# A change to a kernel

A Trainium2 kernel in Tile. Each change is traced through the code before it is run; then its result is given, and at the end why.

## The inputs

From the reference program:

~~~python
D_MODEL = 1024
BATCH = 1
SEQ = 1024
DEPTH = 1
GRID_W = 64
CTX_LEN = 256
NA_HEADS = 8
NA_DH = 64
NA_W = NA_HEADS * NA_DH
NA_KH = 8
NA_KW = 16
GDN_HEADS = 4
GDN_DK = 128
GDN_DV = 128
GDN_W = GDN_HEADS * GDN_DV
GDN_QKV_W = 2 * GDN_HEADS * GDN_DK + GDN_W
GDN_CHUNK = 64
CONV_K = 5
ROPE_AXIS_DIM = GDN_DK // 2
ROPE_BASE = 10000.0
EPS = 1e-6
MIX_W = NA_W + GDN_W
IN_WIDTHS = (NA_W, NA_W, NA_W, NA_W, GDN_QKV_W, GDN_W, 2 * GDN_HEADS, 2 * GDN_HEADS)
IN_DIM = sum(IN_WIDTHS)
IN_SPLITS = tuple(int(s) for s in np.cumsum(IN_WIDTHS)[:-1])
kernel_name = 'hybrid_natten_gdn_diffusion_block'
_drawn_inputs = setup_inputs
def setup_inputs(seed: int = 0) -> dict:
    key = jax.random.key(seed)
    ks = jax.random.split(key, 16)
    f32 = jnp.float32
    nrm = lambda kk, shape, s: jax.random.normal(kk, shape, f32) * s
    x = nrm(ks[0], (BATCH, SEQ, D_MODEL), 1.0)
    c = nrm(ks[1], (BATCH, D_MODEL), 1.0)
    ctx = nrm(ks[2], (BATCH, CTX_LEN, D_MODEL), 1.0)
    c_ctx = nrm(ks[3], (D_MODEL,), 1.0)
    w_ada = nrm(ks[4], (DEPTH, D_MODEL, 3 * D_MODEL), 0.5 * D_MODEL ** -0.5)
    b_ada = nrm(ks[5], (DEPTH, 3 * D_MODEL), 0.01)
    g_pre = 1.0 + nrm(ks[6], (DEPTH, D_MODEL), 0.02)
    g_post = 1.0 + nrm(ks[7], (DEPTH, D_MODEL), 0.02)
    w_in = nrm(ks[8], (DEPTH, D_MODEL, IN_DIM), D_MODEL ** -0.5)
    conv_w = nrm(ks[9], (DEPTH, CONV_K, GDN_QKV_W), CONV_K ** -0.5)
    rpb = nrm(ks[10], (DEPTH, NA_HEADS, 2 * NA_KH - 1, 2 * NA_KW - 1), 0.1)
    A_log = jnp.log(jax.random.uniform(ks[11], (DEPTH, 2, GDN_HEADS), f32, 1.0, 16.0))
    dt = jnp.exp(jax.random.uniform(ks[12], (DEPTH, 2, GDN_HEADS), f32,
                                    math.log(1e-3), math.log(1e-1)))
    dt_bias = dt + jnp.log(-jnp.expm1(-dt))
    gdn_norm_w = 1.0 + nrm(ks[13], (DEPTH, GDN_DV), 0.02)
    w_out = nrm(ks[14], (DEPTH, MIX_W, D_MODEL), MIX_W ** -0.5)
    return {'x': x, 'c': c, 'ctx': ctx, 'c_ctx': c_ctx, 'w_ada': w_ada, 'b_ada': b_ada,
            'g_pre': g_pre, 'g_post': g_post, 'w_in': w_in, 'conv_w': conv_w, 'rpb': rpb,
            'A_log': A_log, 'dt_bias': dt_bias, 'gdn_norm_w': gdn_norm_w, 'w_out': w_out}
def setup_inputs(seed=0):
    import zlib
    import numpy as np
    out = dict(_drawn_inputs(seed))
    spreads = {}
    factors = {'b_ada': 4.821, 'g_pre': 6.551, 'g_post': 8.0, 'rpb': 8.0, 'gdn_norm_w': 8.0}
    for name, (base, spread) in spreads.items():
        noise = np.random.default_rng([zlib.crc32(name.encode()), seed]).standard_normal(out[name].shape)
        drawn = base * np.exp(spread * noise) if base else spread * noise
        out[name] = jnp.asarray(drawn.astype(out[name].dtype))
    for name, factor in factors.items():
        out[name] = (out[name] * factor).astype(out[name].dtype)
    return out
~~~

## The kernel

This version passes the check below. Parts that the changes do not touch are left out, as marked.

~~~python
import math
from contextlib import ExitStack
import ml_dtypes
import numpy as np
import concourse.bass as bass
import concourse.tile as tile
from concourse import mybir
from concourse._compat import with_exitstack
F32 = mybir.dt.float32
F32R = mybir.dt.float32r
I32 = mybir.dt.int32
AF = mybir.ActivationFunctionType
# ... lines 13 to 16 left out
P = 128
D = 1024
# ... lines 19 to 135 left out
class K:
# ... lines 137 to 159 left out
    def setup(self, ctx):
        tc, nc, I = self.tc, self.nc, self.I
        self.cp = ctx.enter_context(tc.tile_pool(name="cp", bufs=1, side="left"))
        self.dp = ctx.enter_context(tc.tile_pool(name="dp", bufs=1, space=DRAM))
# ... lines 164 to 178 left out
    def phase0(self):
# ... lines 180 to 185 left out
        np_, vp, ps = self.np, self.vp, self.ps
# ... lines 187 to 189 left out
        with tc.tile_pool(name="p0", bufs=1, side="right", reuse_waits="tile") as p0:
            nc = self.nc = InOrder(self)
            g0, g1 = [2, 3, 4, 5], [6, 7, 8, 9]
            at = lambda nm, tag, b: ps.tile([P, 512], F32, name=nm, tag=tag, bufs=b)
# ... lines 194 to 300 left out
            def run(g, n):
                for _ in range(n):
                    next(g, None)
# ... lines 304 to 324 left out
            rbt = lambda nm: p0.tile([P, 512], F32, name=f"rb{nm}", tag="rb", bufs=2)
# ... lines 326 to 382 left out
            def load_rows(src, nm, ss, tag, bufs):
                for i in range(src.shape[0] // P):
                    x = p0.tile([P, D], F32, name=f"xr{nm}{i}", tag=tag, bufs=bufs)
                    chain(x, src[i * P:i * P + P, :])
                    nc.scalar.activation(x, x, AF.Square, accum_out=ss[:, i:i + 1])
            def load_t(src, nm, tag, bufs, kk):
                r = []
                for k in range(0, KC, kk):
                    w = p0.tile([P, kk, D // kk], F32, name=f"xt{nm}{k}", tag=tag, bufs=bufs)
# ... lines 392 to 414 left out
            for g in gates:
                next(g)
# ... lines 417 to 446 left out
        self.load(
            bass.AP(gd.tensor, gd.offset, [[SKEW + 1, 16], [16 * SKEW + 31, 8], [1, RPB_LEN]]),
            bass.AP(f.tensor, 0, [[0, 16], [0, 8], [1, RPB_LEN]]))
        self.gate = None
    def res_gate(self, cv, ps, q):
        nc, I = self.nc, self.I
        n = 256 * q
        st = lambda nm: self.wp.tile([P, 512], F32, name=nm, tag="st", bufs=4)
# ... lines 455 to 461 left out
        for k, w in enumerate(wts):
# ... lines 463 to 475 left out
    def load_w(self, pool, c0, n, tag, bufs=(3, 4, 4), halves=2, load=None, ks=None, dst=None, later=None):
# ... lines 477 to 497 left out
    def mm_chan(self, ps, w, hh, hl, t0, n, perm=False, ks=range(KC), first=True):
# ... lines 499 to 511 left out
    def mm_tok(self, ps, w, c0, n, xsel, ks=range(KC)):
# ... lines 513 to 545 left out
    def mm_qk(self, ps, w, i, gr, ks=range(KC), half=None):
# ... lines 547 to 559 left out
                         ks=ks)
    def qk_out(self, p, i, gr, src):
        nc = self.nc
        n, scale, c0 = 512 if gr < 2 else CT, 1.0 if i else 0.125, S * i + 512 * gr
        src, rows = src[:, :n], slice(P * p, P * p + P)
        hi, lo = (self.wp.tile([P, 512], F32R, name=f"s{c}_{'qk'[i]}{p}{gr}", tag="st", bufs=4)[:, :n] for c in "hl")
        kv = lambda v, o: v.rearrange(f"p (n {o}) -> p n c r", r=4, c=64) if i and gr < 2 else v
        nc.scalar.activation(kv(hi, "c r"), kv(src, "r c"), AF.Copy, scale=scale)
        if i:
            nc.vector.tensor_tensor(kv(lo, "c r"), kv(src, "r c"), kv(hi, "c r").bitcast(F32), ALU.subtract)
        else:
            nc.vector.scalar_tensor_tensor(lo, src, scale, hi.bitcast(F32), ALU.mult, ALU.subtract)
        nc.sync.dma_start(self.qk_dram[0, rows, c0:c0 + n], hi.bitcast(F32))
        nc.sync.dma_start(self.qk_dram[1, rows, c0:c0 + n], lo.bitcast(F32))
    def na_proj(self, ap, ps, pairs):
        for p in pairs:
            for i in range(2):
                w = self.load_w(self.wp, 512 * i + P * p, P, f"n{'qk'[i]}{p}")
                for gr in (2, 0, 1)[1 - i:]:
                    pq = ps.tile([P, 512], F32, name=f"p{'qk'[i]}{p}_{gr}", tag="pj", bufs=3)
                    self.mm_qk(pq, w, i, gr)
                    self.qk_out(p, i, gr, pq)
                    yield
            yield from self.gate_proj(ap, ps, p, 1536 + P * p)
    def gate_proj(self, ap, ps, j, c0, w=None):
        nc = self.nc
        w = w or self.load_w(self.wp, c0, P, f"gz{j}")
        for gr in range(2):
            pz = ps.tile([P, 512], F32, name=f"pz{j}_{gr}", tag="pj", bufs=3)
            self.mm_chan(pz, w, self.hh, self.hl, 512 * gr, 512)
            z = self.wp.tile([P, 512], F32, name=f"st_z{j}{gr}", tag="st", bufs=4)
            nc.scalar.activation(z, pz, AF.Tanh, scale=0.5)
            nc.vector.scalar_tensor_tensor(z, z, 1.0, pz, ALU.add, ALU.mult)
            nc.sync.dma_start(self.z_dram[P * j:P * j + P, 512 * gr:512 * gr + 512], z)
            yield
    def na_load(self, na, p):
        nc = self.nc
        if p % 2 == 0:
            na = self.pf
        qk = []
        for hh in range(2):
            r0 = P * p + 64 * hh
            kk = na.tile([P, S + CT], F32, name=f"kk{p}_{hh}", tag=f"kk{hh}")
            for i in range(2):
                self.load(kk[64 * i:64 * i + 64], self.qk_dram[i, r0:r0 + 64, S:])
            qs = []
            for i, c in enumerate("hl"):
                q = na.tile([P, S], F32, name=f"q{c}{p}_{hh}", tag=f"q{c}{hh}")
                for j in range(2):
                    self.load(q[64 * j:64 * j + 64], self.qk_dram[i, r0:r0 + 64, :S])
                qs.append(q)
            qk.append((tuple(q.bitcast(F32R) for q in qs), kk.bitcast(F32R)))
        gd = self.g_dram[:, :]
        gts = []
        for hh in range(2):
            gt = na.tile([P, GW], F32, name=f"gt{p}_{hh}", tag=f"gt{hh}")
            base = RPB_FRONT + (2 * p + hh) * 465 + 3 * 31 + 7
            self.load(gt, bass.AP(gd.tensor, gd.offset + base, [[SKEW, P], [1, GW]]))
            gts.append(gt)
        vv = na.tile([P, 2 * S], F32, name=f"vv{p}", tag="vv").rearrange("p (t n d) -> p t n d", t=4, n=4)
        vd = self.v_dram.rearrange("n c r d -> (c r) n d")
        for ct in range(4):
            c0, n = 4 * KCOL0[ct], 4 * NCOLS[ct]
            self.load(vv[:n, ct], vd[c0:c0 + n, :, P * p:P * p + P])
        return qk, gts, vv
    def pe(self, r):
        if self.last_pe:
            self.order(r, self.last_pe)
        self.last_pe = r.ins.name
    def na_attn(self, na, ps):
        nc = self.nc
        def load(p):
            qk, gts, vv = self.na_pairs.pop(p) if p in self.na_pairs else self.na_load(na, p)
            self.na_first = self.na_first or self.last_load
            self.na_last = self.last_load
            return qk, gts, vv
# ... lines 636 to 641 stand in the diff
        pairs, zs = {0: load(0)}, {}
        for rt in range(2):
            load_z(0, rt)
        units = [(p, rt, ct) for p in range(4) for rt in range(2) for ct in range(4)]
        sums, po, rb, turned, scores = {}, {}, {}, {}, {}
        row = lambda p, rt: zs[p, rt].rearrange("p (a t c) -> p a t c", a=8, t=4)
        def values(j):
            p, rt, ct = units[j]
            if ct == 0:
                po[p, rt] = ps.tile([P, 4, P], F32, name=f"po{p}_{rt}", tag="po", bufs=1)
            self.na_values(p, rt, ct, pairs[p][2], [turned.pop((j, hh)) for hh in range(2)], po[p, rt])
            if ct < 3:
                return
            nc.vector.tensor_tensor(row(p, rt), po[p, rt].rearrange("p t (a c) -> p a t c", a=8), row(p, rt), ALU.mult)
            rs = self.nw.tile([P, 8], F32, name=f"rs{p}_{rt}", tag="rs", bufs=2)
            nc.vector.reciprocal(rs, sums[p, rt].rearrange("p a b -> p (a b)"))
            rb[j] = self.nw.tile([P, 640], F32, name=f"rb{p}_{rt}", tag="pt", bufs=3)[:, :512].rearrange(
                "p (a b) -> p a b", a=8)
            nc.gpsimd.tensor_scalar(rb[j], bc(rs.unsqueeze(2), [P, 8, 64]), 0.5, None, ALU.mult)
        def end(j):
            p, rt, _ = units[j]
            pt = ps.tile([P, 512], F32, name=f"prt{p}_{rt}", tag="po", bufs=1)
            for ct in range(4):
                self.pe(nc.tensor.transpose(pt[:, ct * P:(ct + 1) * P],
                                            rb[j][:, 2 * ct:2 * ct + 2, :].rearrange("p a b -> p (a b)"), self.ident))
            nc.vector.tensor_tensor(row(p, rt), pt.rearrange("p (t a c) -> p a t c", t=4, a=8), row(p, rt), ALU.mult)
            if p < 3:
                self.load(self.m_dram[P * p:P * p + P, 512 * rt:512 * rt + 512], zs[p, rt])
                load_z(p + 1, rt)
            else:
                self.split_m(3, zs[p, rt], 512 * rt)
            if rt == 0:
                return
            if p == 2:
                self.clock += 4
                w = [self.pf.tile([P, n], F32, name=f"early_{t}", tag=t)[:, :D]
                     for t, n in (("qh0", S), ("ql0", S), ("qh1", S), ("ql1", S), ("kk0", S + CT), ("kk1", S + CT))]
                self.split_w(W_ORDER[0], *w[:2])
                self.split_w(W_ORDER[1], *w[2:4])
                self.ms[0] = tuple(v.bitcast(F32R) for v in w[4:])
                self.split_later(self.m_dram[0:P, :], *w[4:])
                self.clock -= 4
        for i in range(2 * len(units) + 3):
            if i < 2 * len(units):
                j, hh = divmod(i, 2)
                p, rt, ct = units[j]
                if (ct, hh) == (0, 0):
                    sums[p, rt] = self.nw.tile([P, 4, 2], F32, name=f"sums{p}_{rt}", tag="sums", bufs=2)
                scores[i] = self.na_scores(ps, p, rt, ct, hh, pairs[p], sums[p, rt])
                if p < 3 and (rt, ct, hh) == (0, 2, 0):
                    self.gate = self.scan_loads
                    pairs[p + 1] = load(p + 1)
                    self.gate = None
            if i >= 3 and i % 2:
                values((i - 3) // 2)
            yield
            if 1 <= i <= 2 * len(units):
                turned[divmod(i - 1, 2)] = self.na_turn(ps, *scores.pop(i - 1))
            if i >= 4 and i % 8 == 2:
                end((i - 4) // 2)
            self.split_piece(1, 2)
            yield
    def split_w(self, k, hi, lo):
        self.wo[k] = (hi.bitcast(F32R), lo.bitcast(F32R))
        self.split_later(self.I["w_out"][k * P:(k + 1) * P, :], hi, lo)
    def split_later(self, src, hi, lo):
        self.pieces.extend((src[:, o:o + 512], hi[:, o:o + 512], lo[:, o:o + 512]) for o in (0, 512))
        self.load_pieces()
    def load_pieces(self):
        while self.pieces and len(self.staged) < 2:
            src, hi, lo = self.pieces.pop(0)
            self.nraw += 1
            raw = self.g3.tile([P, 512], F32, name=f"raw{self.nraw}", tag="wor", bufs=2)
            self.load(raw, src, self.na_last)
            self.staged.append((self.clock, raw, hi, lo))
    def split_piece(self, n=1, wait=0):
        nc = self.nc
        self.clock += 1
        for _ in range(n):
            if not self.staged or self.clock - self.staged[0][0] < wait:
                return
            _, raw, hi, lo = self.staged.pop(0)
            self.order(nc.scalar.copy(hi.bitcast(F32R), raw), self.last_exp)
            nc.gpsimd.tensor_tensor(lo.bitcast(F32R), raw, hi, ALU.subtract)
            self.load_pieces()
    def split_m(self, k, z, o=0):
        nc = self.nc
        if k not in self.ms:
            if k == 3:
                w = self.g3.tile([P, 18, P], F32, name=f"m{k}", tag="kq", bufs=2).rearrange("p t c -> p (t c)")
                w = w[:, :D], w[:, D:2 * D]
            else:
                w = [self.g3.tile([P, 10, P], F32, name=f"m{c}{k}", tag="kt", bufs=2).rearrange("p t c -> p (t c)")[:, :D]
                     for c in "hl"]
            self.ms[k] = tuple(v.bitcast(F32R) for v in w)
        hi, lo = (v[:, o:o + z.shape[1]] for v in self.ms[k])
        nc.scalar.copy(hi, z)
        nc.vector.tensor_tensor(lo, z, hi.bitcast(F32), ALU.subtract)
    def na_scores(self, ps, p, rt, ct, hh, pair, sums):
        nc = self.nc
        u = 4 * rt + ct
        nco = NCOLS[ct]
        n, m = 12 * nco, 4 * nco
        mo = MOFF[(rt, CTYPE[ct])]
        gt = pair[1][hh]
        gv = bass.AP(gt.tensor, gt[:, (4 * (1 - rt)) * 31 + GCOL0[ct]:].offset,
                     [list(gt.ap[0]), [4 * 31, 3], [1, nco], [31, 4]])
        if ct != 2:
            self.gm[hh] = self.gms[self.gmi % 3]
            self.gmi += 1
            r = nc.gpsimd.tensor_tensor(self.gm[hh][:, 384 - n:384].rearrange("p (n c r) -> p n c r", c=nco, r=4), gv,
                                    self.mk[:, mo:mo + n].rearrange("p (n c r) -> p n c r", c=nco, r=4), ALU.add)
            self.last_gm = r.ins.name
        gm = self.gm[hh]
        sc = ps.tile([P, 1024], F32, name=f"sc{p}_{u}_{hh}", tag="sc", bufs=1)
        pl, pc = sc[:, :512], sc[:, 512:768]
        qs, kk = pair[0][hh]
        for i, a in enumerate(qs):
            self.pe(nc.tensor.matmul(pc, a[:, u * P:(u + 1) * P], kk[:, S:S + CT], start=(i == 0), stop=(i == 1)))
        kv = kk[:, 256 * rt:256 * rt + 768].rearrange("p (n f) -> p n f", f=256)[:, :, 4 * KCOL0[ct]:4 * KCOL0[ct] + m]
        for i, a in enumerate(qs):
            self.pe(nc.tensor.matmul(pl[:, 512 - n:].rearrange("p (n f) -> p n f", f=m), a[:, u * P:(u + 1) * P], kv,
                                     start=(i == 0), stop=(i == 1)))
        nm = self.nw.tile([P, 1], F32, name=f"nm{p}_{u}_{hh}", tag="nm", bufs=4)
        pt = self.nw.tile([P, 640], F32, name=f"pt{p}_{u}_{hh}", tag="pt", bufs=3)
        nc.vector.tensor_tensor_reduce(pt[:, 384 - n:], sc[:, 512 - n:768], gm[:, 384 - n:], -1.0, 3.0e38, ALU.add, ALU.min, nm)
# ... lines 768 to 785 stand in the diff
        nc = self.nc
        m = 4 * NCOLS[ct]
        for cc in range(2):
            for hh in (1, 0):
                hb = 64 * hh
                self.pe(nc.tensor.matmul(po[hb:hb + 64, ct, :], self.vcx[:, cc, P * p + hb:P * p + hb + 64],
                                         turned[hh][1][:, cc, :], start=(cc == 0), stop=False, tile_position=(0, hb)))
        for rc in range(3):
            for hh in (1, 0):
                hb = 64 * hh
                self.pe(nc.tensor.matmul(po[hb:hb + 64, ct, :], vv[:m, ct, rt + rc, hb:hb + 64],
                                         turned[hh][0][:m, rc * P:(rc + 1) * P],
                                         start=False, stop=(rc == 2), tile_position=(0, hb)))
    def phase2(self):
        tc, nc, I = self.tc, self.nc, self.I
        ps = self.ps
        with tc.tile_pool(name="cv", bufs=1, side="right", reuse_waits="tile") as cv:
            self.yd = {}
            rope = cv.tile([P, 1536], F32, name="rope")
            nc.sync.dma_start(rope, I["rope"])
            self.ssq = self.cp.tile([P, 4, 8], F32, name="ssq")
            self.fill, self.ready = self.projections(cv), []
            kq, conv, toks = {}, {}, {}
            def step(h, c):
                if c in "QKV":
                    i = "QKV".index(c)
                    conv[c] = self.conv(cv, ps, 4 * i + h, f"{'qkv'[i]}{h}", i > 0)
                elif c == "p":
                    next(self.fill)
                elif c == "G":
                    self.gate_prep(cv, ps)
                elif c == "F":
                    self.delta_front(cv, ps, h, kq[h])
                elif c == "R":
                    self.res_gate(cv, ps, h)
                elif c == "T":
                    toks[h] = self.qk_tok(cv, ps, h, conv["Q"], conv["K"], rope)
                elif c == "B":
                    kq[h] = self.qk_back(cv, ps, h, toks[h])
                else:
                    for t0 in (0, 2, 6):
                        n = 2 if t0 == 0 else 4
                        pt = ps.tile([P, 4, P], F32, name=f"vtp{h}_{t0}", tag="tb", bufs=2)
                        for t in range(t0, t0 + n):
                            nc.tensor.transpose(pt[:, t - t0, :], conv["V"][:, self.col(t):self.col(t) + P], self.ident)
                        vs = self.wp.tile([P, 512], F32, name=f"vs{h}_{t0}", tag="st", bufs=4).rearrange("p (t c) -> p t c", t=4)
                        nc.scalar.activation(vs[:, :n, :], pt[:, :n, :], AF.Copy, scale=0.5)
                        nc.sync.dma_start(self.vt_dram[h][:, t0:t0 + n, :], vs[:, :n, :])
            blocks = iter(())
            for h in range(4):
                for c in "QK":
                    step(h, c)
                    next(blocks, None)
                for _ in blocks:
                    pass
                step(h - 1, "F") if h else step(h, "G")
                if h == 3:
                    blocks = self.inv_pairs(cv)
                for c in ("RVpppTUpB", "RppVTpUBp", "RVTpUpB", "VRppTppUB")[h]:
                    step(h, c)
                    next(blocks, None)
            step(3, "F")
            for _ in blocks:
                pass
    def projections(self, pool):
        for h in range(1, 4):
            yield from self.gate_proj(pool, self.ps, 4 + h, 3584 + P * h)
        yield from self.na_proj(pool, self.ps, [1])
        w = self.load_w(self.wp, [(1024, 264)], 264, "nv0", halves=4)
        for t in range(2, 12, 2):
            self.values(pool, w, 0, [t % 10, t % 10 + 1], 2 if t == 2 else 1)
            yield
        self.ready.append(True)
        yield from self.na_proj(pool, self.ps, [2, 3])
    def conv(self, cv, ps, chunk, tag, has_ctx):
        nc = self.nc
# ... lines 862 to 888 left out
    def qk_tok(self, cv, ps, h, qa, ka, rope):
        nc, col = self.nc, self.col
        toks = []
        for which, acc in ((1, qa), (0, ka)):
# ... lines 893 to 909 left out
            for t0, n, pt, tok in pts:
# ... lines 911 to 913 left out
                if t0:
                    rot = cv.tile([P, 4, P], F32, name=f"rot{h}_{which}{t0}", tag="sr", bufs=2)
                    x5, r5 = (v.rearrange("p t (a s c) -> p (t a) s c", a=2, s=2) for v in (tok, rot))
                    xs = bass.AP(tok.tensor, tok[:, 0, 32:].offset, [list(tok.ap[0]), [64, 8], [-32, 2], [1, 32]])
# ... lines 918 to 938 left out
    def gate_prep(self, vp, ps):
        tc, nc, I = self.tc, self.nc, self.I
        gt = self.gates
        T = lambda nm, pool: pool.tile([P, 4, 2, 10], F32, name=nm)
# ... lines 943 to 994 left out
    def delta_front(self, g3, ps, h, kq):
        nc = self.nc
        gcd = self.gc_dram[:, :]
        for t0 in range(0, 10, 2):
            em = g3.tile([P, 2, 2, P], F32, name=f"em{h}_{t0}", tag="em", bufs=5)
            nc.sync.dma_start(em, bass.AP(gcd.tensor, gcd.offset + (20 * h + t0) * P, [[0, P], [10 * P, 2], [1, 2 * P]]))
# ... lines 1001 to 1016 left out
                for t in (t0, t0 + 1):
                    nc.vector.scalar_tensor_tensor(pm[:, d, t - t0, :], pk[:, t - t0, 0, :], self.nsc[:, h, d, t:t + 1],
                                                   em[:, d, t - t0, :], ALU.mult, ALU.mult)
                if t0:
                    nc.vector.tensor_tensor(qe[:, d], pk[:, :, 1, :], em[:, d], ALU.mult)
                    nc.gpsimd.affine_select(qe[:, d], qe[:, d], [[0, 2], [1 - 2 * d, P]], ALU.is_ge, 0.0, base=0,
                                            channel_multiplier=2 * d - 1)
            nc.sync.dma_start(self.pm_dram[h][:, :, t0:t0 + 2, :], pm)
            if t0:
                nc.sync.dma_start(self.qe_dram[h][:, :, t0 - 2:t0, :], qe)
        ad, pd = self.ab_dram[:, :], self.pm_dram[h][:, :, :, :]
        for b in range(4):
            nc.sync.dma_start(bass.AP(ad.tensor, ad.offset + (80 * h + 20 * b) * 1024, [[32, 32], [1024, 20], [1, 32]]),
                              bass.AP(pd.tensor, pd.offset + 32 * b * (20 * P + 1), [[20 * P, 32], [P, 20], [1, 32]]))
    def inv_load(self, g, ab):
        nc = self.nc
        n = min(120, 320 - 120 * g)
        nc.sync.dma_start(ab[:n], self.ab_dram[120 * g:120 * g + n])
        ab = ab[:n].rearrange("p (a b) -> p a b", a=32)
        return ab
    def inv_groups(self, gs, tile):
        abs_ = [self.inv_load(g, tile(f"ab{g}", S)) for g in gs]
        vbs = [tile(f"vb{g}", S) for g in gs]
        tb = tile(f"tb{gs[0]}", 256 * len(gs))
        yield
        yield from self.inv_blocks(gs, abs_, vbs, [tb[:, 256 * i:256 * i + 256] for i in range(len(gs))])
    def inv_pairs(self, pool):
        nc = self.nc
        ab = pool.tile([P, 2 * S], F32, name="ab", tag="ab")
        tb = pool.tile([P, 480], F32, name="tb", tag="tb")[:120]
        for g in range(2):
            w = self.inv_load(g, ab[:, S * g:S * g + S])
            nc.gpsimd.affine_select(w, w, [[-1, 32], [1, 32]], ALU.is_gt, 0.0, base=0, channel_multiplier=0)
        ab = ab[:120].rearrange("p (g a b) -> p g a b", g=2, a=32)
        nc.gpsimd.memset(bass.AP(ab.tensor, ab.offset, [list(ab.ap[0]), [S, 2], [33, 32]]), 1.0)
        yield
        for m in range(30, 0, -1):
            n = 31 - m
            t3 = tb[:, :2 * m * n].rearrange("p (g a b) -> p g a b", g=2, a=m)
            nc.vector.tensor_tensor(t3, bc(ab[:, :, 0:m, m:m + 1], [120, 2, m, n]), bc(ab[:, :, m:m + 1, m + 1:], [120, 2, m, n]),
                                    ALU.mult)
            nc.vector.tensor_tensor(ab[:, :, 0:m, m + 1:], ab[:, :, 0:m, m + 1:], t3, ALU.add)
            if m % 2 == 0:
                yield
        yield
        for g in range(2):
            self.yd[g] = self.dp.tile([120, 32, 32], F32, name=f"yd{g}")
            nc.sync.dma_start(self.yd[g], ab[:, g])
    def inv_blocks(self, gs, abs_, vbs, tbs):
        nc = self.nc
        vbs = [vb[:ab.shape[0]].rearrange("p (a b) -> p a b", a=32) for ab, vb in zip(abs_, vbs)]
        for vb in vbs:
            vf = vb.rearrange("p a b -> p (a b)")
            nc.gpsimd.memset(vf, 0.0)
            nc.gpsimd.memset(bass.AP(vb.tensor, vf.offset, [list(vf.ap[0]), [33, 32]]), 1.0)
        for m in range(31, 0, -1):
            n = 32 - m
            t3s = [tb[:ab.shape[0], :m * n].rearrange("p (a b) -> p a b", a=m) for ab, tb in zip(abs_, tbs)]
            for ab, vb, t3 in zip(abs_, vbs, t3s):
                r = ab.shape[0]
                nc.vector.tensor_tensor(t3, bc(ab[:, 0:m, m:m + 1], [r, m, n]), bc(vb[:, m:m + 1, m:], [r, m, n]),
                                        ALU.mult)
            for vb, t3 in zip(vbs, t3s):
                nc.vector.tensor_tensor(vb[:, 0:m, m:], vb[:, 0:m, m:], t3, ALU.add)
            if m % 3 == 0:
                yield
        yield
        for g, vb in zip(gs, vbs):
            self.yd[g] = self.dp.tile([vb.shape[0], 32, 32], F32, name=f"yd{g}")
            nc.sync.dma_start(self.yd[g], vb)
    def inv_merge(self, g3, ps, h):
        nc = self.nc
        pm = []
        for d in range(2):
            pool, tag = (g3, f"pm{d}") if h % 2 else (self.pf, f"kk{d}")
            pm.append(pool.tile([P, 10, P], F32, name=f"pmf{h}_{d}", tag=tag))
# ... lines 1093 to 1099 stand in the diff
        vl = self.vls[h % 2]
# ... lines 1101 to 1107 stand in the diff
        vx = self.pf.tile([P, S], F32, name=f"vx{h}", tag="ql1")
        flat = lambda w: w.rearrange("p d t c -> p (d t c)")
        nc.vector.transpose(vx, vl)
        nc.vector.transpose(flat(vd), vx.rearrange("p (j s) -> p s j", s=32)[:, :20])
        nc.vector.transpose(flat(ld), flat(vd))
        cp = nc.scalar.copy
        for b in range(4):
            sl = slice(32 * b, 32 * b + 32)
            cp(tm[0][sl, :, sl], vd[sl, 0])
        yield
        zt = g3.tile([P, 2, 10, 32], F32, name=f"zt{h}", tag="zt", bufs=1)
        for d in range(2):
            pz = ps.tile([P, 10, 32], F32, name=f"tz{h}_{d}", tag="ta", bufs=3)
            for t in range(10):
                for b in (0, 2):
                    s1, s2 = slice(32 * b, 32 * b + 32), slice(32 * b + 32, 32 * b + 64)
                    nc.tensor.matmul(pz[s2, t, :], pm[d][s1, t, s2], ld[s1, d, t, :], start=True, stop=True,
                                     tile_position=(32 * b, 32 * b + 32))
            for b in (0, 2):
                s2 = slice(32 * b + 32, 32 * b + 64)
                nc.scalar.copy(zt[s2, d], pz[s2])
        for b in range(4):
            sl = slice(32 * b, 32 * b + 32)
            cs = slice(32 * (b % 2), 32 * (b % 2) + 32)
            cp(xo[sl, :, cs], ld[sl, 0] if b < 2 else vd[sl, 1])
            nc.gpsimd.tensor_copy(tm[1][sl, :, sl], ld[sl, 1])
        yield
        for d in range(2):
            pu = ps.tile([P, 10, 32], F32, name=f"tu{h}_{d}", tag="tb", bufs=2)
            where = [(r, r + c - 1) for r in (1, 3) for c in (0, 1) if (r, c) != ((3, 1), (1, 0))[d]]
            for t in range(10):
                for r, c in where:
                    s2, sc = slice(32 * r, 32 * r + 32), slice(32 * c, 32 * c + 32)
                    a, b = (zt, vd) if c < r else (vd, zt)
                    nc.tensor.matmul(pu[sc, t, :], a[s2, d, t, :], b[s2, d, t, :], start=True, stop=True,
                                     tile_position=(32 * r, 32 * c))
            for r, c in where:
                sc, so = slice(32 * c, 32 * c + 32), slice(32 * (c ^ 1), 32 * (c ^ 1) + 32)
                dst = tm[d][sc, :, so] if (c < r) == (d == 0) else xo[sc, :, 32:64] if c < r else xo[sc, :, 0:32]
                nc.vector.tensor_copy(dst, pu[sc])
        yield
        z2 = g3.tile([P, 2, 10, 64], F32, name=f"z2{h}", tag="z2", bufs=1)
        A, B = slice(0, 64), slice(64, 128)
        parts = [(d, t0, 5) for d in range(2) for t0 in (0, 5)]
        for d, t0, n in parts:
            pz = ps.tile([P, 8, 64], F32, name=f"tz2{h}_{d}{t0}", tag="ta", bufs=3)
            for t in range(n):
                lo = xo[A, t0 + t, :] if d == 0 else tm[1][A, t0 + t, A]
                nc.tensor.matmul(pz[B, t, :], pm[d][A, t0 + t, B], lo, start=True, stop=True, tile_position=(0, 64))
            nc.scalar.copy(z2[B, d, t0:t0 + n], pz[B, :n])
        yield
        for t0 in (0, 5):
            pus = [ps.tile([P, 8, 64], F32, name=f"tu2{h}_{d}{t0}", tag="tb", bufs=2) for d in range(2)]
            for t in range(5):
                nc.tensor.matmul(pus[0][A, t, :], z2[B, 0, t0 + t, :], tm[0][B, t0 + t, B], start=True, stop=True,
                                 tile_position=(64, 0))
                nc.tensor.matmul(pus[1][B, t, :], xo[B, t0 + t, :], z2[B, 1, t0 + t, :], start=True, stop=True,
                                 tile_position=(64, 64))
            nc.vector.tensor_copy(tm[0][A, t0:t0 + 5, B], pus[0][A, :5])
            nc.vector.tensor_copy(tm[1][B, t0:t0 + 5, A], pus[1][B, :5])
        for d in range(2):
            nc.sync.dma_start(self.tm_dram[h][:, d], tm[d])
        yield
    def delta_load(self, g3, h):
        nc = self.nc
        tl = lambda nm, n, b: g3.tile([P, n, P], F32, name=f"{nm}{h}", tag=nm, bufs=b)
        kq, v, kt_, tm, qe = tl("kq", 18, 2), tl("v", 10, 2), tl("kt", 10, 2), tl("tm", 20, 2), tl("qe", 16, 1)
        for i, (dst, src) in enumerate(((tm, self.tm_dram[h]), (v, self.vt_dram[h]), (kt_, self.kt_dram[h]),
                                        (kq, self.kq_dram[h]), (qe, self.qe_dram[h]))):
            if h or i >= 4:
                self.gate = self.na_first
            self.load(dst, src)
        self.gate = None
        self.scan_loads = self.last_load
        if h == 0:
            fl = lambda t: t.rearrange("p h d t -> p (h d t)")
# ... lines 1184 to 1188 left out
        return kq, v, kt_, *(w.rearrange("p (d t) c -> p d t c", d=2) for w in (tm, qe))
    def delta_scan(self, g3, ps):
# ... lines 1191 to 1194 left out
        for h in range(4):
# ... lines 1196 to 1199 left out
            for i in range(10):
                if i == 3 and h < 3:
                    nxt = self.delta_load(g3, h + 1)
                if (h, i) == (3, 1):
                    w = [g3.tile([P, n, P], F32, name=f"early_{t}", tag=t, bufs=2).rearrange("p t c -> p (t c)")
                         for t, n in (("o", 8), ("tm", 20))]
# ... lines 1206 to 1210 left out
            next(ends)
        yield
        yield from ends
    def delta_step(self, g3, ps, h, i, ts, ops, st, chain, o, seen, ends):
        nc = self.nc
        kq, v, kt_, tm, qe = ops
        po = self.po if i > 2 else None
        nm = [f"{h}_{d}_{t}" for d, t in enumerate(ts)]
        dirs = [(d, t, chain[d]) for d, t in enumerate(ts)]
        y, vn, kd = [], [], []
        for d, t, pa in dirs:
            if i < 9:
                kd.append(g3.tile([P, P], F32, name=f"kd{nm[d]}", tag="kdt", bufs=3))
# ... lines 1224 to 1227 left out
            if d:
                vb = g3.tile([P, P], F32, name=f"vb{nm[d]}", tag="vbt", bufs=2)
# ... lines 1230 to 1232 left out
            if i:
                self.pe(nc.tensor.matmul(pa, kq[:, t, :], st[d], start=True, stop=True))
                y.append(g3.tile([P, P], F32, name=f"y{nm[d]}", tag="yt", bufs=2))
# ... lines 1236 to 1242 left out
        if i == 2:
            next(ends, None)
        if i:
            yield
        if i == 2:
            next(ends, None)
            po = self.po = ps.tile([P, 2, 2, P], F32, name=f"pos{h}", tag="os", bufs=1)
        for d, t, pa in dirs:
            self.pe(nc.tensor.matmul(pa, tm[:, d, t, :], y[d], start=True, stop=True))
            vn.append(g3.tile([P, P], F32, name=f"vn{nm[d]}", tag="vnt", bufs=4))
# ... lines 1253 to 1259 left out
        if i < 9:
            for d, t, pa in dirs:
                self.pe(nc.tensor.matmul(pa, kd[d], vn[d], start=True, stop=True))
                sn = g3.tile([P, P], F32, name=f"s{nm[d]}", tag=f"st{d}", bufs=3)
# ... lines 1264 to 1318 left out
    def phase4(self, p4, ps, last):
        nc, I = self.nc, self.I
        g3 = self.g3
        tl = lambda c, k: p4.tile([P, D], F32, name=f"{c}{k}")
        gt = lambda tag, n: g3.tile([P, n, P], F32, name=f"fin{tag}", tag=tag, bufs=2).rearrange("p t c -> p (t c)")
        late = dict(zip(W_ORDER[5:], [(w[:, :D], w[:, D:2 * D]) for w in (gt("tm", 20), gt("kq", 18))] + [(None, None)]))
        late[W_ORDER[3]] = (self.spare, tl("wl", W_ORDER[3]))
        late[W_ORDER[4]] = (tl("wh", W_ORDER[4]), tl("wl", W_ORDER[4]))
# ... lines 1327 to 1335 left out
        def split_in():
            for i, k in enumerate(ms):
                raw = raws[i % 4]
                mh, ml = (tl(c, k).bitcast(F32R) for c in ("mh", "ml"))
# ... lines 1340 to 1347 left out
        def products(py, t, n, ks, c0=0, cols=512):
# ... lines 1349 to 1355 left out
        for tg in range(0, 8, 4):
# ... lines 1357 to 1366 left out
            if tg == 0:
# ... lines 1368 to 1370 left out
                for _ in range(2):
                    next(parts)
                self.split_piece(2)
                for i, k in enumerate(W_ORDER[:6]):
                    next(parts, None)
# ... lines 1376 to 1379 left out
                    if i == 3:
                        self.split_w(7, g3.tile([P, 8, P], F32, name="wh7", tag="o", bufs=2).rearrange(
                            "p t c -> p (t c)"), tl("wl", 7))
# ... lines 1383 to 1387 left out
                nc.sync.dma_start(ggb, bass.AP(gd.tensor, gd.offset, [[0, P], [1, D]]))
# ... lines 1389 to 1398 left out
                t, n = tn
                for c0 in range(0, 512, LAST if tn == (7, 1) else 512):
                    products(pys[tn], *tn, rest, c0, LAST if tn == (7, 1) else 512)
                if n:
                    self.out_tile(p4, ps, t, [pys[t, n] for n in range(2)], ggb,
                                  *xs[t % 2])
    def out_tile(self, p4, ps, t, py, ggb, x, y):
        nc, I = self.nc, self.I
        nc.sync.dma_start(x, I["x"][t * P:(t + 1) * P, :])
        cuts = [0, 512, 1024] if t < 7 else [0, *range(512, 1025, LAST)]
        parts = [slice(a, b) for a, b in zip(cuts, cuts[1:])]
        ss = p4.tile([P, 4], F32, name=f"yss{t}", tag="yss", bufs=2)
        for i, nn in enumerate(parts):
            src = py[nn.start // 512][:, nn.start % 512:(nn.stop - 1) % 512 + 1]
            sq = y[:, nn] if t < 7 else ps.tile([P, 512], F32, name=f"ysq{i}", tag="tc", bufs=1)[:, :nn.stop - nn.start]
            nc.scalar.activation(sq, src, AF.Square, accum_out=ss[:, i:i + 1])
            nc.vector.tensor_tensor(y[:, nn], src, ggb[:, nn], ALU.mult)
        v = p4.tile([P, 2], F32, name=f"yv{t}", tag="yv", bufs=2)
        nc.gpsimd.tensor_scalar(v[:, 0:1], ss[:, 0:1], D * EPS, None, ALU.add)
        for i in range(1, len(parts)):
            nc.gpsimd.tensor_scalar(v[:, 0:1], ss[:, i:i + 1], v[:, 0:1], None, ALU.add)
        r = v[:, 1:2]
        nc.gpsimd.tensor_tensor(r, v[:, 0:1], self.mhalf, ALU.pow)
        for nn in parts:
            nc.vector.scalar_tensor_tensor(y[:, nn], y[:, nn], r, x[:, nn], ALU.mult, ALU.add)
            nc.sync.dma_start(self.out[t * P:(t + 1) * P, nn], y[:, nn])
    def phase_a2(self):
        tc, ps = self.tc, self.ps
        with tc.tile_pool(name="a2", bufs=1, side="right", reuse_waits="tile") as ap:
            ready = self.ready
            buf = lambda nm, tag, n: self.pf.tile([P, n], F32, name=f"{nm}_{tag}", tag=tag)
            def blocks():
                vv = buf("ab", "vv", 2 * S)
                yield from self.inv_groups((2,), lambda nm, n: buf("tb2", "qh0", n) if n < S else vv[:, :S] if "ab" in nm
                                           else vv[:, S:])
                self.mk = self.pf.tile([P, MTOT], mybir.dt.bfloat16, name="mk")
                self.load(self.mk, self.I["masks"])
                while len(ready) < 4:
                    yield
                self.na_pairs = {0: self.na_load(None, 0)}
                yield
            def merges():
                heads = [self.inv_merge(ap, ps, h) for h in range(4)]
                for c in MERGES.split():
                    h = int(c[0])
                    while c[1:] == "l" and (8 * h + 7) // 12 not in self.yd:
                        yield
                    next(heads[h])
                    if c[1:] == "e":
                        ready.append(h)
                    yield
            pr, gens = self.fill, (blocks(), merges())
            credit = [0.0, 0.0]
            first = True
            for _ in range(4):
                next(pr)
            for _ in pr:
                for i, (g, r) in enumerate(zip(gens, (4, 1.5))):
                    credit[i] += r
                    while credit[i] > 0:
                        if i:
                            with tc.high_priority(offset=200):
                                next(g, None)
                        elif first:
                            first = False
                            with tc.high_priority(offset=300):
                                next(g, None)
                        else:
                            next(g, None)
                        credit[i] -= 1
            for g in gens:
                for _ in g:
                    pass
    def phase_b(self):
        tc = self.tc
        g3 = self.g3
# ... lines 1475 to 1486 stand in the diff
                self.phase4(p4, ps, sc)
    def run(self):
        tc = self.tc
        with ExitStack() as ctx:
            self.setup(ctx)
            dt = lambda nm, shape: self.dp.tile(shape, F32, name=nm)
            self.kq_dram = [dt(f"kq_dram{h}", [P, 18, P]) for h in range(4)]
            self.pm_dram = [dt(f"pm_dram{h}", [P, 2, 10, P]) for h in range(4)]
            self.kt_dram = [dt(f"kt_dram{h}", [P, 10, P]) for h in range(4)]
            self.vt_dram = [dt(f"vt_dram{h}", [P, 10, P]) for h in range(4)]
            self.tm_dram = [dt(f"tm_dram{h}", [P, 2, 10, P]) for h in range(4)]
            self.qe_dram = [dt(f"qe_dram{h}", [P, 2, 8, P]) for h in range(4)]
            self.qk_dram = self.dp.tile([2, 512, S + S + CT], F32, name="qk_dram")
            self.ab_dram = dt("ab_dram", [320, 1024])
            self.z_dram = dt("z_dram", [D, S])
            self.m_dram = dt("m_dram", [D, S])
            with tc.tile_pool(name="np", bufs=1, side="right", reuse_waits="tile") as self.np, ExitStack() as fx:
                with tc.tile_pool(name="wp", bufs=1, side="left", reuse_waits="tile") as self.wp, \
                     tc.tile_pool(name="hp", bufs=1, side="left", reuse_waits="tile") as self.hp, \
                     tc.tile_pool(name="as", bufs=1, space=PSUM, reuse_waits="tile") as self.ps:
                    with tc.tile_pool(name="vp", bufs=1, side="right", reuse_waits="tile") as self.vp:
                        self.phase0()
                    self.phase2()
                    self.pf = fx.enter_context(tc.tile_pool(name="pf", bufs=1, side="right", reuse_waits="tile"))
                    self.phase_a2()
                with tc.tile_pool(name="g3", bufs=1, side="left", reuse_waits="tile") as self.g3:
                    self.phase_b()
@with_exitstack
def hybrid_kernel(ctx, tc, I, out, dbg=None):
    K(tc, I, out, dbg).run()
def kernel(**inputs):
    import concourse.bacc as bacc
    from concourse.bass_utils import run_bass_kernel_spmd
    nc = bacc.Bacc("TRN2", target_bir_lowering=False, num_devices=1)
    arrays = layout_inputs(inputs)
    I = {k: nc.dram_tensor(f"in_{k}", v.shape, mybir.dt.from_np(v.dtype), kind="ExternalInput").ap()
         for k, v in arrays.items()}
    out = nc.dram_tensor("out_y", (S, D), F32, kind="ExternalOutput").ap()
    with tile.TileContext(nc, schedule_with_timeline_sim=True) as tc:
        hybrid_kernel(tc, I, out)
    r = run_bass_kernel_spmd(nc, [{f"in_{k}": v for k, v in arrays.items()}], core_ids=[0])
    return r.results[0]["out_y"].reshape(1, S, D)
~~~

## The check

Each version is built for the chip and then run in the instruction-level simulator with its race detector on. The run must end, and the outputs must be finite and agree with the reference within bounds. A version can fail by a data race, a semaphore race, a deadlock, NaN or inf, wrong values, a read of memory that it has not written, or a refusal by the build. The simulator fills memory that was never written with NaN and refuses most reads of bytes that still belong to an earlier tile. Tile gives a tile its slot at its first write; tiles of one tag take their slots in the order in which the code first writes them, while other ready work may be reordered; a deadlock over slots is found when the kernel is built.

## Change 1, to the kernel above

~~~diff
--- before.py
+++ after.py
@@ -636,6 +636,7 @@
         def load_z(p, rt):
             zs[p, rt] = na.tile([P, 512], F32, name=f"zs{p}_{rt}", tag=f"zs{rt}", bufs=1)
             self.load(zs[p, rt], self.z_dram[P * p:P * p + P, 512 * rt:512 * rt + 512])
+        self.nw_small()
         self.gms, self.gmi = [self.nw.tile([P, 640], F32, name=f"gm{i}") for i in range(3)], 0
         for g in self.gms:
             nc.gpsimd.memset(g[:, 384:], 0.0)
@@ -768,18 +769,22 @@
         self.last_exp = nc.scalar.activation(pt[:, 384 - n:], pt[:, 384 - n:], AF.Exp, bias=nm, scale=-1.0,
                                              accum_out=sums[:, ct, hh:hh + 1]).ins.name
         return f"{p}_{u}_{hh}", m, pt
+    def nw_small(self):
+        self.tcxs = [self.nw.tile([P, 2, P], F32, name=f"tcx{i}") for i in range(3)]
+        self.tls = [self.nw.tile([P, 384], F32, name=f"tl{i}") for i in range(3)]
+        self.turns = 0
     def na_turn(self, ps, nm, m, pt):
         nc = self.nc
         pc = ps.tile([P, 256], F32, name=f"tc{nm}", tag="tc", bufs=1)
         pl = ps.tile([P, 384], F32, name=f"tr{nm}", tag="tr", bufs=1)
         for cc in range(2):
             self.pe(nc.tensor.transpose(pc[:, cc * P:(cc + 1) * P], pt[:, 384 + cc * P:384 + (cc + 1) * P], self.ident))
-        tcx = self.nw.tile([P, 2, P], F32, name=f"tcx{nm}", tag="tcx", bufs=3)
+        tcx, tl = self.tcxs[self.turns % 3], self.tls[self.turns % 3]
+        self.turns += 1
         nc.scalar.copy(tcx.rearrange("p c q -> p (c q)"), pc)
         for rc in range(3):
             self.pe(nc.tensor.transpose(pl[:m, rc * P:(rc + 1) * P], pt[:, 384 + (rc - 3) * m:384 + (rc - 2) * m],
                                         self.ident))
-        tl = self.nw.tile([P, 384], F32, name=f"tl{nm}", tag="tl", bufs=3)
         nc.scalar.copy(tl[:m, :], pl[:m, :])
         return tl, tcx
     def na_values(self, p, rt, ct, vv, turned, po):
@@ -1093,7 +1098,10 @@
             nc.sync.dma_start(pm[d][0:96], self.pm_dram[h][0:96, d])
         if h == 0:
             self.vls = [self.pf.tile([P, S], F32, name=f"vl{i}", tag=f"q{c}") for i, c in enumerate(("l0", "h1"))]
-            self.tms = [g3.tile([P, 10, P], F32, name=f"tm{i}") for i in range(3)]
+            tm0 = g3.tile([P, 10, P], F32, name="tm0")
+        vd, ld = (g3.tile([P, 2, 10, 32], F32, name=f"{c}d{h}", tag=f"{c}d", bufs=2) for c in "vl")
+        if h == 0:
+            self.tms = [tm0] + [g3.tile([P, 10, P], F32, name=f"tm{i}") for i in (1, 2)]
             self.xo = g3.tile([P, 10, 64], F32, name="xo")
             for w in (*self.vls, *self.tms, self.xo):
                 nc.gpsimd.memset(w, 0.0)
@@ -1101,7 +1109,6 @@
         for b in range(4):
             g, i = divmod(8 * h + 2 * b, 12)
             nc.sync.dma_start(vl[32 * b:32 * b + 20], self.yd[g][10 * i:10 * i + 20].rearrange("t j i -> t (j i)"))
-        vd, ld = (g3.tile([P, 2, 10, 32], F32, name=f"{c}d{h}", tag=f"{c}d", bufs=2) for c in "vl")
         xo = self.xo
         tm = [self.tms[h % 2], self.tms[2]]
         yield
@@ -1475,12 +1482,18 @@
         self.wo, self.ms, self.pieces, self.staged, self.clock, self.nraw = {}, {}, [], [], 0, 0
         self.last_pe = None
         with tc.tile_pool(name="bs", bufs=1, space=PSUM, reuse_waits="tile") as ps:
+            ps.tile([P, 512], F32, name="tc_", tag="tc", bufs=1)
             sc = self.delta_scan(g3, ps)
             with tc.tile_pool(name="nw", bufs=1, side="left", reuse_waits="tile") as self.nw, \
                  tc.tile_pool(name="na", bufs=1, side="right", reuse_waits="tile") as na:
                 done = 0
-                for i, _ in enumerate(self.na_attn(na, ps)):
-                    while done < min(118, 1 + max(0, i - 2) * 117 // 127):
+                attn = self.na_attn(na, ps)
+                for i in range(131):
+                    with ExitStack() as early:
+                        if i < 6:
+                            early.enter_context(tc.high_priority(offset=300))
+                        next(attn)
+                    while done < min(118, 1 + max(0, i - 6) * 117 // 123):
                         next(sc)
                         done += 1
             with tc.tile_pool(name="p4", bufs=1, side="right", reuse_waits="tile") as p4:
~~~

### Trace

1. Diff, in order.
 - `na_attn`: `self.nw_small()` is called before the `gms` tiles.
 - `nw_small`/`na_turn`: `tcx` and `tl`, formerly tags with `bufs=3`, become three fixed `nw` tiles each, picked by `self.turns % 3`.
 - `inv_merge`: `tm0` is made first, then `vd`/`ld`, then `tm1`, `tm2`; the tags of `vd`/`ld` are unchanged.
 - `phase_b`: `ps.tile(... name="tc_", tag="tc", bufs=1)` is made and dropped; the attention loop becomes `for i in range(131)` with `next(attn)`, the first six under `tc.high_priority(offset=300)`; the scan pacing goes from `(i - 2) * 117 // 127` to `(i - 6) * 117 // 123`.

2. Fixed `tcx`/`tl`: can a turn overwrite one not yet consumed?
 - At trip i the code runs `values((i - 3) // 2)` if i is odd, then `turned[divmod(i - 1, 2)] = self.na_turn(...)`.
 - i=1 makes turn 0 (slot 0). i=2 makes turn 1 (slot 1). i=3 runs `values(0)` on turns 0 and 1, then makes turn 2 (slot 2). i=4 makes turn 3 in slot 0, whose reads by `values(0)` were already traced. i=5 reads turns 2 and 3, then writes turn 4 to slot 1.
 - Middle, i=33: `values(15)` reads turns 30 and 31 (slots 0, 1), then turn 32 goes to slot 2. Last, i=64 writes turn 63 (slot 0) and i=65 reads turns 62 and 63 (slots 2, 0).
 - Every overwrite comes in code order after the reads, and Tile orders write-after-read on the tile.

3. Does any read of `tl` touch unwritten rows? `nc.scalar.copy(tl[:m, :], pl[:m, :])` writes rows up to m, and `na_values` reads `turned[hh][0][:m, ...]` with `m = 4 * NCOLS[ct]` of the same unit. The m returned by `na_scores` is `4*nco`, the same figure. `tcx` is written whole. Closed.
 Space: three of [P,256] and three of [P,384], the same bytes as the tags with three buffers.

4. `inv_merge` order: does a name or tag change? `tm0`, `tm1`, `tm2` keep their names, and all are in `self.tms` before the memset loop. `vd` and `ld` are local to each head and are still bound before `nc.vector.transpose(flat(vd), ...)`. Slots are given at first write, so moving the `tile()` call leaves the order of first writes alone. The total is unchanged.

5. The `tc_` tile: does it take a bank? It is 512 fp32, 2 KiB, one bank, and `tc` has one buffer already used by [P,256] and by `ysq` of [P,512]. It is never written, so it holds no slot and is never read. The tag size is a bank in either case, since PSUM is padded to one bank.

6. High priority for six steps: can it cross the tensor order? Every matmul and transpose in the printed `na_attn` path goes through `self.pe`, which orders it after `last_pe` in code order. Data waits are still generated by Tile. The context is left before the `while` that calls `next(sc)`, so scan work is not raised. Steps 0 to 5 cover trips 0, 1 and 2: scores 0 to 2 and turns 0 and 1. `pt` has three buffers, `sc`, `tc`, `tr` one each; first writes in a tag stay in code order. No cycle shows in the printed lines.

7. Does `range(131)` run the generator to its end? The old loop, `for i, _ in enumerate(self.na_attn(na, ps))`, ran it to exhaustion.
 - `units` has 4·2·4 = 32 entries, so `range(2 * len(units) + 3)` is 67 trips, 0 to 66.
 - Each trip has two `yield`s: one after the `values` test and one after `self.split_piece(1, 2)`. That is 134 yields, numbered 0 to 133. Trip i yields 2i and 2i+1.
 - No yield precedes the trips: `load(0)` and `load_z` are plain calls.
 - 131 calls end at yield 130 = 2·65, the first yield of trip 65. `values(31)` has run there, on odd i=65.
 - Left unrun: the second half of trip 65, where `1 <= i <= 64` is false and 65 % 8 = 1, so only `split_piece`; then all of trip 66.

8. What does trip 66 hold? 66 < 64 is false and 66 is even, so its first half only yields. Its second half tests `if i >= 4 and i % 8 == 2`: 66 % 8 = 2, so `end((66 - 4) // 2)` = `end(31)`. Unit 31 is p=3, rt=1, ct=3.
 Check against earlier trips: i=10 gives `end(3)`, p=0, rt=0; i=58 gives `end(27)`, p=3, rt=0. The count fits eight ends, and the eighth is never reached.

9. Who else could do that work? `end(31)` makes the last normalisation of `zs[3, 1]` and calls `self.split_m(3, zs[p, rt], 512 * rt)` with offset 512. In `split_m`, `hi, lo` are columns `o:o + 512` of `self.ms[3]`. `end(27)` filled columns 0 to 511 only. For p=3 the branch does not load `m_dram`, so the DRAM copy has no such rows from here. After the loop comes only the `p4` pool and `self.phase4(p4, ps, sc)`; it is given `sc`, not `attn`. Nothing resumes the generator.

10. Is the missing half read? `self.ms[3]` is one tile of 18·128 = 2304 columns on tag `kq`, hi in 0 to 1023 and lo in 1024 to 2047. Columns 512 to 1023 and 1536 to 2047 have no writer. Phase 4's body of `products` is left out, but it forms all eight token tiles (`for tg in range(0, 8, 4)`), and the second four need mix rows 384 to 511 for tokens 512 to 1023, which exist only in this tile. The slot earlier held a `kq` operand from `delta_load`, so those bytes belong to an earlier tile and the simulator refuses their read. The build has no visible reason to stop before that, because the tile does have a first write.

11. The skipped `split_piece` calls: work left in `staged` may be taken by `self.split_piece(2)` in phase 4; the left-out lines decide this, and it ranks below step 10. Pacing: at i=129, `1 + 123 * 117 // 123` = 118, so the scan reaches 118.

12. Forecast: the rotation, the moved tiles and the priority close. The short loop drops `end(31)` on every schedule, so half of `ms[3]` stays unwritten over an earlier tile's bytes, and the output projection of tokens 512 to 1023 should be refused at its read. Wrong values would be the outcome only if that read were let through.

Verdict before the run: it reads memory that it has not written, or goes out of bounds (chance of passing: 4 in 100).

### Result

The version read memory that it had not written, or went out of bounds.

~~~text
RuntimeError: Attempt to read data for sbuf tensor m3_8509 (id: 1189) accessed memory that's potentially conflicting with
  - kq2_6770 (line 1180, id: 849)
~~~

## Trying a fix

Steps 7 to 10 found this fault: `m3_8509` (id 1189) is `ms[3]`, whose second halves `end(31)` never writes under `range(131)`, and `kq2_6770` (line 1180, id 849) is the slot's earlier operand. A repair must supply all 134 resumptions.

~~~diff
--- before.py
+++ after.py
@@ -1489,5 +1489,5 @@
                 done = 0
                 attn = self.na_attn(na, ps)
-                for i in range(131):
+                for i in range(134):
                     with ExitStack() as early:
                         if i < 6:
~~~

The 134th `next(attn)` runs the second half of trip 66, so `end(31)` fills columns 512 to 1023 and 1536 to 2047 of `ms[3]` before phase 4. No 135th call is made, so `StopIteration` cannot rise. The scan stays capped at 118, and no tile is added beyond the original's. The remaining risk is a second fault in phase 4, or a schedule that now deadlocks with the extra trips; both look small. Chance of passing: 90 in 100.

The patched version passed the check.

The pass confirms that the three added resumptions cure the fault and that no second one showed; the patched version was not run on a chip. Nothing of the change is given up and no order is added: the scan had already reached 118, so the extra passes of the loop only resume `attn`. The count stays a literal, and no other printed place needs the same mending.

## Why change 1 failed

A generator runs only as far as it is resumed, and a tile half that is never written still belongs to the slot's earlier tile; the check states that the simulator refuses most such reads. Before the change, `for i, _ in enumerate(self.na_attn(na, ps))` ran the generator to its end, so `end(31)` always came before `phase4`.

A chip would be harmed (not run): by the code the read finds values of the earlier `kq` operand where the mix for tokens 512 to 1023 belongs. The reading line itself is left out, likely the output products in `phase4`.

The trace in hindsight. Steps 7 and 8 decided it, and their counts hold when recounted; so do step 10's column ranges. Step 10 rested on the left-out body of `products` for the read; the message confirms the tile that is read and its earlier owner, though not the reading line. Step 11 left the skipped `split_piece` calls open, and the runs do not settle what their loss alone would have done, since the patched version makes them again. Its pass fits the closing of the rotated tiles, the moved tiles and the priority in steps 2 to 6.

To carry over. When a `for` over a generator is replaced by a fixed count of `next` calls, count the generator's yields and check what work lies after the last one reached, here the final `end` that fills half of a tile read later.
